# A change to a kernel

A Trainium2 kernel in Tile for eight cores. Each change is traced through the code before it is run; then its result is given, and at the end why.

## The inputs

From the reference program:

~~~python
D_MODEL = 1024
BATCH = 1
SEQ = 2048
DEPTH = 1
GRID_W = 64
NA_HEADS = 8
NA_HEAD_DIM = 64
NA_WIDTH = NA_HEADS * NA_HEAD_DIM
NA_ROWS = 8
NA_COLS = 16
RET_HEADS = 4
RET_QK_DIM = 64
RET_V_DIM = 2 * RET_QK_DIM
RET_QK_WIDTH = RET_HEADS * RET_QK_DIM
RET_V_WIDTH = RET_HEADS * RET_V_DIM
RET_CHUNK = 128
ROPE_BASE = 10000.0
MIX_WIDTH = NA_WIDTH + RET_V_WIDTH
IN_WIDTH = 3 * NA_WIDTH + 2 * RET_QK_WIDTH + 2 * RET_V_WIDTH
D_FF = 4 * D_MODEL
EPS = 1e-6
NEG = -1e30
kernel_name = 'hybrid_natten_retention_encoder'
F32 = jnp.float32
_drawn_inputs = setup_float32
def setup_float32(seed: int = 0) -> dict:
    key = jax.random.key(0)
    ks = jax.random.split(key, 12)
    base_decay = -(5.0 + jnp.arange(RET_HEADS, dtype=F32)) * float(np.log(2.0))
    x = jax.random.normal(ks[0], (BATCH, SEQ, D_MODEL), F32)
    w_in = jax.random.normal(ks[1], (DEPTH, D_MODEL, IN_WIDTH), F32) * D_MODEL ** -0.5
    w_out = jax.random.normal(ks[2], (DEPTH, MIX_WIDTH, D_MODEL), F32) * MIX_WIDTH ** -0.5
    na_rpb = jax.random.normal(ks[3], (DEPTH, NA_HEADS, 2 * NA_ROWS - 1, 2 * NA_COLS - 1), F32) * 0.02
    ret_decay_fwd = base_decay[None] + 0.05 * jax.random.normal(ks[4], (DEPTH, RET_HEADS), F32)
    ret_decay_bwd = base_decay[None] + 0.05 * jax.random.normal(ks[5], (DEPTH, RET_HEADS), F32)
    ret_norm_gain = 1.0 + 0.02 * jax.random.normal(ks[6], (DEPTH, RET_V_WIDTH), F32)
    norm_mix = 1.0 + 0.02 * jax.random.normal(ks[7], (DEPTH, D_MODEL), F32)
    norm_mlp = 1.0 + 0.02 * jax.random.normal(ks[8], (DEPTH, D_MODEL), F32)
    w_up = jax.random.normal(ks[9], (DEPTH, D_MODEL, D_FF), F32) * D_MODEL ** -0.5
    w_down = jax.random.normal(ks[10], (DEPTH, D_FF, D_MODEL), F32) * D_FF ** -0.5
    norm_final = 1.0 + 0.02 * jax.random.normal(ks[11], (D_MODEL,), F32)
    return {'x': x, 'w_in': w_in, 'w_out': w_out, 'na_rpb': na_rpb,
            'ret_decay_fwd': ret_decay_fwd, 'ret_decay_bwd': ret_decay_bwd,
            'ret_norm_gain': ret_norm_gain, 'norm_mix': norm_mix, 'norm_mlp': norm_mlp,
            'w_up': w_up, 'w_down': w_down, 'norm_final': norm_final}
def setup_float32(seed=0):
    import zlib
    import numpy as np
    out = dict(_drawn_inputs(seed))
    spreads = {}
    factors = {'na_rpb': 45.176,
     'ret_norm_gain': 6.505,
     'norm_mix': 3.152,
     'norm_mlp': 10.913,
     'norm_final': 7.988}
    for name, (base, spread) in spreads.items():
        noise = np.random.default_rng([zlib.crc32(name.encode()), seed]).standard_normal(out[name].shape)
        drawn = base * np.exp(spread * noise) if base else spread * noise
        out[name] = __import__('jax').numpy.asarray(drawn.astype(out[name].dtype))
    for name, factor in factors.items():
        out[name] = (out[name] * factor).astype(out[name].dtype)
    return out
def setup_inputs():
    return {k: jnp.asarray(v).astype(jnp.bfloat16) for k, v in setup_float32(0).items()}
~~~

## The kernel

This version passes the check below.

~~~python
import numpy as np
import ml_dtypes
import concourse.bass as bass
import concourse.tile as tile
from concourse import mybir
from concourse.libnrt import (PhysicalAddress, get_dma_mask_from_physical,
                               logical_to_physical_core_id)
F32 = mybir.dt.float32
BF16 = mybir.dt.bfloat16
ALU = mybir.AluOpType
ACTF = mybir.ActivationFunctionType
GROUPS = [list(range(8))]
NEG = -1e30
EPS = 1e-6
PADF, TW, HW_ = 32, 40, 672
def input_shard_spec():
    return {"x": (None, ("core_a", "core_b", "hbm"), None)}
def _row0(core, t):
    return 3 if core == 0 else 0 if core == 7 else 2 * t
def _consts():
    bf = ml_dtypes.bfloat16
    eye = np.eye(128, dtype=np.float32)
    flip = eye.reshape(4, 32, 128)[:, ::-1].reshape(128, 128)
    ident = np.concatenate([eye, flip], 1).astype(bf)
    mask = np.zeros((8, 2, 2, 2, 2, 32, 9, 40), np.float32)
    for c in range(8):
        for t in range(2):
            for hf in range(2):
                for ri in range(2):
                    rs = min(max(4 * c + 2 * t + ri - 4, 0), 24)
                    gr = 4 * c - 4 + _row0(c, t) + np.arange(9)
                    rv = (gr >= rs) & (gr < rs + 8)
                    cq = 32 * hf + np.arange(32)
                    lo = np.clip(cq - 8, 0, 48)
                    kc = 24 * hf + np.arange(40)
                    cv = (kc[None] >= lo[:, None]) & (kc[None] < lo[:, None] + 16)
                    ok = (rv[None, :, None] & cv[:, None, :])[::-1]
                    mask[c, t, hf, ri] = np.where(ok, 0.0, NEG)[None]
    mask = mask.reshape(8, 2, 2, 128, 360).transpose(0, 3, 1, 2, 4).astype(bf)
    pos = np.arange(2048, dtype=np.float64)
    inv = 1.0 / (10000.0 ** (np.arange(0, 64, 2) / 64.0))
    ang = pos[:, None] * inv[None]
    cs = np.stack([np.cos(ang), np.sin(ang)], 1)
    rope = np.stack([cs, cs * 0.125], 1).astype(np.float32)
    rope = rope.reshape(8, 2, 128, 2, 2, 32).transpose(0, 2, 1, 3, 4, 5).reshape(8, 128, 256)
    i = np.arange(128)
    ri_ = np.maximum(i[None, :] - i[:, None], 0)
    rj_ = np.maximum(i[:, None] - i[None, :], 0)
    cols = np.zeros((128, 16), np.float32)
    cols[:, 0], cols[:, 1] = i + 1, 128 - i
    cols[:, 2], cols[:, 3] = 127 - i, i
    f = i < 64
    cols[:, 4] = np.where(f, 128, 0)
    cols[:, 5] = np.where(f, 0, 128)
    cols[:, 6] = f
    cols[:, 7] = ~f
    cols[:, 8] = -0.5
    cols[:, 9], cols[:, 10] = 255 - i, 128 + i
    cst = np.concatenate([ri_, rj_, cols], 1).astype(np.float32)
    em = np.zeros((8, 128, 2, 8), np.float32)
    for c in range(8):
        for s in range(8):
            if s < c:
                em[c, :64, 0, s] = 256 * (c - 1 - s)
                em[c, :64, 1, s] = 1
            if s > c:
                em[c, 64:, 0, s] = 256 * (s - c - 1)
                em[c, 64:, 1, s] = 1
    percore = np.concatenate([rope, em.reshape(8, 128, 16)], 2).astype(np.float32)
    return ident, mask, cst, percore
def _chip_info(cache, arm):
    rank = arm.logical % 8
    key = (arm.node_id_4, arm.logical - rank)
    if key not in cache:
        pas = [PhysicalAddress.from_phys(logical_to_physical_core_id(key[1] + r, arm.node_id_4), node_id=arm.node_id_4)
               for r in range(8)]
        mask = 0xFFFF
        for a in pas:
            for b in pas:
                mask &= get_dma_mask_from_physical(a.phys, b.phys)
        cache[key] = (pas, mask)
    pas, mask = cache[key]
    assert pas[rank] == arm.pa
    return rank, pas, mask
NENG = 8
def kernel(tc, ins, outs):
    nc = tc.nc
    x, w_in, w_out, w_up, w_down = ins["x"], ins["w_in"], ins["w_out"], ins["w_up"], ins["w_down"]
    out = outs[0]
    ident_np, mask_np, cst_np, percore_np = _consts()
    ident_d = nc.inline_tensor(ident_np, name="identc")
    mask_d = nc.inline_tensor(mask_np, name="maskc")
    cst_d = nc.inline_tensor(cst_np, name="cstc")
    percore_d = nc.inline_tensor(percore_np, name="percorec")
    pid = nc.partition_id()
    first, last = (8 - pid) >> 3, (pid + 1) >> 3
    row0 = (first * 3, first + 2 - last * 2)
    POOL = mybir.EngineType.Pool
    cache = {}
    from contextlib import ExitStack
    with ExitStack() as es:
        cp = es.enter_context(tc.tile_pool(name="cp", bufs=1))
        wp = es.enter_context(tc.tile_pool(name="wp", bufs=7))
        psA = es.enter_context(tc.tile_pool(name="psA", bufs=4, space=bass.MemoryType.PSUM))
        psB = es.enter_context(tc.tile_pool(name="psB", bufs=2, space=bass.MemoryType.PSUM))
        psC = es.enter_context(tc.tile_pool(name="psC", bufs=2, space=bass.MemoryType.PSUM))
        dp = es.enter_context(tc.tile_pool(name="dp", bufs=1, space=bass.MemoryType.DRAM))
        es.enter_context(tc.manual_schedule(engines={POOL, mybir.EngineType.SP}))
        ees = es.enter_context(ExitStack())
        ep = ees.enter_context(tc.tile_pool(name="ep", bufs=1))
        wk = ees.enter_context(tc.tile_pool(name="wk", bufs=2))
        wk3 = ees.enter_context(tc.tile_pool(name="wk3", bufs=4))
        KEEP = {"gmf", "ident", "gmix", "xt", "fing", "junk", "mT", "epst", "xs", "hT", "diag"}
        def T(shape, dt, name):
            return (cp if name in KEEP else ep).tile(shape, dt, name=name)
        def PS(pool, tag, cols=512, dt=F32):
            return pool.tile([128, cols], dt, name=tag, tag=tag)
        head = ExitStack()
        head.enter_context(tc.manual_schedule())
        nc.scalar.preload_act_table_set("natural_log_exp_and_others")
        xt = T([128, 2, 1024], BF16, "xt")
        xv = x[0].rearrange("(t p) d -> p t d", p=128)
        nc.sync.dma_start(out=xt[:, 0, :], in_=xv[:, 0, :])
        nc.scalar.dma_start(out=xt[:, 1, :], in_=xv[:, 1, :])
        wv = w_in[0].rearrange("(k p) n -> p k n", p=128)
        def wtile():
            return wp.tile([128, 8, 512], BF16, name="wch", tag="wch")
        identt = T([128, 256], BF16, "ident")
        nc.sync.dma_start(out=identt[:], in_=ident_d[:])
        ident, flip = identt[:, 0:128], identt[:, 128:256]
        gmix = T([128, 16], BF16, "gmix")
        gmf = T([128, 8], F32, "gmf")
        nc.scalar.dma_start(out=gmix[:, 0:8], in_=ins["norm_mix"][0].rearrange("(k p) -> p k", p=128))
        w_g = {}
        for g in (1, 3, 2, 0, 4, 5):
            w_g[g] = wtile()
        for hh in range(2):
            nc.sync.dma_start(out=w_g[1][:, :, hh * 256:(hh + 1) * 256], in_=wv[:, :, 512 + hh * 256:512 + (hh + 1) * 256])
        epst = T([128, 1], F32, "epst")
        rps = T([8, HW_], BF16, "rps")
        nc.vector.memset(rps[:], 0.0)
        nc.vector.memset(epst[:], EPS)
        nc.gpsimd.dma_start(
            out=rps[:, PADF:PADF + 600].rearrange("h (r c) -> h r c", c=TW)[:, :, 0:31],
            in_=ins["na_rpb"][0])
        kwin = T([128, 12, 4, 64], BF16, "kwin")
        vw = [T([120, 2, 3, 520], BF16, f"vw{t}") for t in range(2)]
        sall = T([128, 8, 512], BF16, "sall")
        ces = ExitStack()
        cc = ces.enter_context(tc.collective(replica_groups=GROUPS, shared_outs=[kwin[:], vw[0][:], vw[1][:], sall[:]], sems=4))
        ksem, vsem, vsem1, ssem = cc.sems
        cst = T([128, 272], F32, "cst")
        nc.gpsimd.dma_start(out=cst[:], in_=cst_d[:])
        rpd = dp.tile([8, HW_], BF16, name="rpd")
        nc.gpsimd.dma_start(out=rpd[:], in_=rps[:])
        brw = [T([128, 4, 368], BF16, f"brw{t}") for t in range(2)]
        def load_brw(t):
            first_row = row0[t] + (3 - 2 * t)
            for ri in range(2):
                for par in range(2):
                    base = rpd[par:par + 1, bass.ds((first_row - ri) * TW + (PADF + 15 - 8 - 31), 8)]
                    src = bass.AP(tensor=base.tensor, offset=base.offset, ap=[[1, 32], [2 * HW_, 4], [1, 368]])
                    p0 = ri * 64 + par * 32
                    nc.sync.dma_start(out=brw[t][p0:p0 + 32, :, :], in_=src)
        for g in (3, 2):
            nc.gpsimd.memset(w_g[g][:, 0, 0:1], 0.0)
            nc.sync.dma_start(out=w_g[g][:], in_=wv[:, :, g * 512:(g + 1) * 512])
            if g == 3:
                load_brw(0)
        z12 = T([128, 12], BF16, "z12")
        nc.gpsimd.dma_start(out=z12[:, 0:4], in_=ins["ret_decay_fwd"][0:1, :].broadcast_to([128, 4]))
        nc.gpsimd.dma_start(out=z12[:, 4:8], in_=ins["ret_decay_bwd"][0:1, :].broadcast_to([128, 4]))
        pcs = T([128, 272], F32, "pcs")
        nc.gpsimd.dma_start(out=pcs[:], in_=percore_d[bass.ds(pid, 1), :, :].rearrange("o p f -> (o p) f"))
        mT = T([128, 8, 256], BF16, "mT")
        vt = T([128, 2, 8, 65], BF16, "vt")
        nc.gpsimd.memset(vt[:], 1.0)
        qz = T([128, 4, 2, 4, 2, 32], BF16, "qz")
        nc.gpsimd.memset(qz[:], 0.0)
        kvm = T([128, 2, 512], BF16, "kvm")
        qpad = T([128, 2, 2, 2, 128], BF16, "qpad")
        mask = T([128, 2, 2, 360], BF16, "mask")
        nc.gpsimd.dma_start(out=mask[:], in_=mask_d[bass.ds(pid, 1), :, :, :, :].rearrange("o p t h f -> (o p) t h f"))
        bias = T([128, 4, 4, 360], BF16, "bias")
        hT = T([128, 8, 256], BF16, "hT")
        ss = T([128, 2], F32, "ss")
        rstd = T([128, 2], F32, "rstd")
        xs = T([128, 2, 1024], BF16, "xs")
        junk = T([128, 1024], BF16, "junk")
        def transpose_1024(src, dst, t, goff, split=False):
            for h2 in range(2):
                pt = PS(psC, "pt", 1024, BF16)
                for k in range(4):
                    c0 = (4 * h2 + k) * 128
                    nc.tensor.transpose(pt[:, k * 128:(k + 1) * 128], src[:, c0:c0 + 128], ident[:])
                if split and h2 == 1:
                    for k in range(4):
                        nc.scalar.activation(out=dst[:, 4 + k, t * 128:(t + 1) * 128], in_=pt[:, k * 128:(k + 1) * 128], func=ACTF.Copy,
                                             scale=gmf[:, 4 + k:5 + k])
                    continue
                ks = slice(4 * h2, 4 * h2 + 4)
                nc.vector.tensor_tensor(out=dst[:, ks, t * 128:(t + 1) * 128], in0=pt[:, 0:512].rearrange("p (k c) -> p k c", k=4),
                                        in1=gmix[:, goff + 4 * h2:goff + 4 * h2 + 4].unsqueeze(2).broadcast_to([128, 4, 128]), op=ALU.mult)
        for t in range(2):
            nc.scalar.activation(out=junk[:], in_=xt[:, t, :], func=ACTF.Square, accum_out=ss[:, t:t + 1])
            nc.scalar.activation(out=rstd[:, t:t + 1], in_=ss[:, t:t + 1], func=ACTF.Ln, scale=1.0 / 1024, bias=epst[:])
            nc.scalar.activation(out=rstd[:, t:t + 1], in_=rstd[:, t:t + 1], func=ACTF.Exp, scale=-0.5)
            nc.vector.tensor_scalar(out=xs[:, t, :], in0=xt[:, t, :], scalar1=rstd[:, t:t + 1], scalar2=None, op0=ALU.mult)
        nc.vector.tensor_copy(out=gmf[:], in_=gmix[:, 0:8])
        for t in range(2):
            transpose_1024(xs[:, t, :], hT, t, 0, split=True)
        lg = T([128, 12], F32, "lg")
        nc.vector.tensor_copy(out=z12[0:64, 8:12], in_=z12[0:64, 0:4])
        nc.vector.tensor_copy(out=z12[64:128, 8:12], in_=z12[64:128, 4:8])
        nc.scalar.activation(out=lg[:], in_=z12[:], func=ACTF.Exp)
        nc.scalar.activation(out=lg[:], in_=lg[:], func=ACTF.Ln, scale=-1.0, bias=1.0)
        xz = T([128, 3, 4, 2], F32, "xz")
        for j, c in enumerate((256, 257, 265, 259, 258, 266)):
            nc.vector.tensor_scalar(out=xz[:, j // 2, :, j % 2], in0=lg[:, 4 * (j % 2):4 * (j % 2) + 4], scalar1=cst[:, c:c + 1],
                                    scalar2=None, op0=ALU.mult)
        a01 = T([128, 2, 4], F32, "a01")
        for j in range(2):
            nc.vector.tensor_scalar(out=a01[:, j, :], in0=lg[:, 8:12], scalar1=cst[:, 260 + j:261 + j], scalar2=None, op0=ALU.mult)
        nc.scalar.activation(out=xz[:], in_=xz[:], func=ACTF.Exp)
        nc.scalar.activation(out=a01[:], in_=a01[:], func=ACTF.Exp)
        dmat = T([128, 4, 128], F32, "dmat")
        raw = T([128, 2, 2, 4, 2, 32], F32, "raw")
        dtmp = raw[:, 0].rearrange("p q h c d -> p (q h c d)").rearrange("p (h e) -> p h e", h=4)
        for dst, c0, l0 in ((dmat[:], 0, 0), (dtmp, 128, 4)):
            nc.gpsimd.tensor_tensor(out=dst, in0=cst[:, c0:c0 + 128].unsqueeze(1).broadcast_to([128, 4, 128]),
                                    in1=lg[:, l0:l0 + 4].unsqueeze(2).broadcast_to([128, 4, 128]), op=ALU.mult)
        nc.gpsimd.tensor_tensor(out=dmat[:], in0=dmat[:], in1=dtmp, op=ALU.add)
        wst = T([128, 4, 8], F32, "wst")
        nc.vector.tensor_tensor(out=wst[:], in0=pcs[:, 256:264].unsqueeze(1).broadcast_to([128, 4, 8]),
                                in1=lg[:, 8:12].unsqueeze(2).broadcast_to([128, 4, 8]), op=ALU.mult)
        qkr = T([128, 2, 2, 4, 64], BF16, "qkr")
        qx = T([128, 2, 4, 2, 64], BF16, "qx")
        kz = T([128, 2, 4, 2, 64], BF16, "kz")
        rope = pcs[:, 0:256].rearrange("p (t q c d) -> p t q c d", t=2, q=2, c=2)
        kzb = T([128, 2, 4, 64], BF16, "kzb")
        def rope_part(eng, kind, dst):
            m = T([128, 4, 2, 4, 32], F32, f"ropem{kind}")
            cosb = rope[:, :, kind, 0, :].unsqueeze(2).broadcast_to([128, 2, 4, 32])
            sinb = rope[:, :, kind, 1, :].unsqueeze(2).broadcast_to([128, 2, 4, 32])
            x1, x2 = raw[:, :, kind, :, 0, :], raw[:, :, kind, :, 1, :]
            eng.tensor_tensor(out=m[:, 0], in0=x1, in1=cosb, op=ALU.mult)
            eng.tensor_tensor(out=m[:, 1], in0=x2, in1=sinb, op=ALU.mult)
            yield 0
            eng.tensor_tensor(out=m[:, 2], in0=x1, in1=sinb, op=ALU.mult)
            eng.tensor_tensor(out=m[:, 3], in0=x2, in1=cosb, op=ALU.mult)
            yield 0
            qv = qkr[:, kind].rearrange("p t h (c d) -> p t h c d", c=2)
            eng.tensor_tensor(out=qv[:, :, :, 0, :], in0=m[:, 0], in1=m[:, 1], op=ALU.subtract)
            eng.tensor_tensor(out=qv[:, :, :, 1, :], in0=m[:, 2], in1=m[:, 3], op=ALU.add)
            yield 0
            for t in range(2):
                eng.tensor_tensor(
                    out=dst[:, t], in0=qkr[:, kind, t].unsqueeze(2).broadcast_to([128, 4, 2, 64]),
                    in1=xz[:, kind * (1 + t)].unsqueeze(3).broadcast_to([128, 4, 2, 64]), op=ALU.mult)
                if kind == 1:
                    eng.tensor_tensor(out=kzb[:, t], in0=qkr[:, 1, t], in1=xz[:, 2 - t, :, t].unsqueeze(2).broadcast_to([128, 4, 64]), op=ALU.mult)
                yield 0
        def featmajor(g, f2):
            pa = PS(psA, "pa")
            for fi in range(2):
                f = f2 * 2 + fi
                for k in range(8):
                    nc.tensor.matmul(pa[:, fi * 256:(fi + 1) * 256], lhsT=w_g[g][:, k, f * 128:(f + 1) * 128], rhs=hT[:, k, :],
                                     start=(k == 0), stop=(k == 7))
            return pa
        def tokmajor(g, t):
            pa = PS(psA, "pa")
            for k in range(8):
                nc.tensor.matmul(pa[:], lhsT=hT[:, k, t * 128:(t + 1) * 128], rhs=w_g[g][:, k, :], start=(k == 0), stop=(k == 7))
            return pa
        kown = T([128, 4, 4, 64], BF16, "kown")
        for f2 in range(2):
            pav = featmajor(1, f2)[:].rearrange("p (a r c) -> p a r c", a=2, r=4)
            nc.scalar.copy(out=kown[:, :, f2 * 2:f2 * 2 + 2, :].rearrange("p r a c -> p a r c"), in_=pav)
            nc.vector.tensor_copy(out=kwin[:, 4:8, f2 * 2:f2 * 2 + 2, :].rearrange("p r a c -> p a r c"), in_=pav)
        for arm in tc.SwitchCoreId([POOL], n=512):
            rank, pas, msk = _chip_info(cache, arm)
            to = ((8, pas[(rank - 1) % 8]), (0, pas[(rank + 1) % 8]))
            assert bin(msk).count("1") == NENG
            cc.remote_dma_fused([bass.RemoteDMATransfer(
                dma_engine_mask=msk, srcs=[kown[:]],
                dsts=[bass.Dst(kwin[:, r:r + 4], rid=p.rid, pnc=p.pnc, write_sem=ksem.sem) for r, p in to])])
        nc.gpsimd.memset(w_g[0][:, 0, 0:1], 0.0)
        nc.sync.dma_start(out=w_g[0][:], in_=wv[:, :, 0:512])
        load_brw(1)
        nc.sync.dma_start(out=w_g[4][:], in_=wv[:, :, 4 * 512:5 * 512])
        nc.scalar.activation(out=wst[:], in_=wst[:], func=ACTF.Exp)
        nc.vector.tensor_tensor(out=wst[:], in0=wst[:], in1=pcs[:, 264:272].unsqueeze(1).broadcast_to([128, 4, 8]), op=ALU.mult)
        diag = T([128, 32, 128], BF16, "diag")
        def mkdiag(lo, hi):
            nc.gpsimd.tensor_tensor(out=diag[:, lo:hi], in0=ident.unsqueeze(1).broadcast_to([128, hi - lo, 128]),
                                    in1=wst[:].rearrange("p h s -> p (h s)")[:, lo:hi].unsqueeze(2).broadcast_to([128, hi - lo, 128]), op=ALU.mult)
        nc.gpsimd.memset(qpad[:], 0.0)
        nc.gpsimd.memset(kvm[:], 0.0)
        mkdiag(0, 32)
        for t in range(2):
            pa = tokmajor(3, t)
            nc.scalar.copy(out=raw[:, t].rearrange("p q h c d -> p (q h c d)"), in_=pa[:])
        nc.scalar.activation(out=dmat[:], in_=dmat[:], func=ACTF.Exp)
        for _ in rope_part(nc.vector, 1, kz):
            pass
        for t in range(2):
            pa = tokmajor(2, t)
            nc.scalar.copy(out=vt[:, t, :, 0:64], in_=pa[:].rearrange("p (h d) -> p h d", h=8))
        for arm in tc.SwitchCoreId([POOL], n=512):
            rank, pas, msk = _chip_info(cache, arm)
            for t, sem in ((0, vsem), (1, vsem1)):
                pieces = []
                for lr in range(4):
                    for hf in range(2):
                        src = vt[(lr % 2) * 64 + 24 * hf:(lr % 2) * 64 + 24 * hf + 40, lr // 2].rearrange("p h d -> p (h d)")
                        dsts = []
                        for dd in (-1, 0, 1):
                            to = (rank + dd) % 8
                            k = 4 + lr - 4 * dd - _row0(to, t)
                            if 0 <= k < 9:
                                dsts.append(bass.Dst(vw[t][(k % 3) * 40:(k % 3) * 40 + 40, hf, k // 3, :], rid=pas[to].rid, pnc=pas[to].pnc, write_sem=sem.sem))
                        if dsts:
                            pieces.append(([bass.Src(src)], dsts))
                cc.remote_dma_fused([bass.RemoteDMATransfer(dma_engine_mask=msk, pieces=pieces)])
        def add_bias(eng, u):
            t, hf = divmod(u, 2)
            eng.tensor_tensor(out=bias[:, u], in0=brw[t][:, :, 8 - 8 * hf:368 - 8 * hf],
                              in1=mask[:, t, hf].unsqueeze(1).broadcast_to([128, 4, 360]), op=ALU.add)
        nc.gpsimd.memset(w_g[5][:, 0, 0:1], 0.0)
        nc.sync.dma_start(out=w_g[5][:], in_=wv[:, :, 5 * 512:6 * 512])
        cc.wait_inc(ksem, 2 * NENG, acquire=[kwin[:, 0:4], kwin[:, 8:12]])
        cc.wait_inc(vsem, 3 * NENG, acquire=[vw[0][:]])
        cc.wait_inc(vsem1, 3 * NENG, acquire=[vw[1][:]])
        for _ in rope_part(nc.gpsimd, 0, qx):
            pass
        retg = T([128, 512], BF16, "retg")
        nc.gpsimd.dma_start(out=retg[:], in_=ins["ret_norm_gain"][0:1, :].broadcast_to([128, 512]))
        fing = T([128, 1024], BF16, "fing")
        nc.gpsimd.dma_start(out=gmix[:, 8:16], in_=ins["norm_mlp"][0].rearrange("(k p) -> p k", p=128))
        nc.gpsimd.dma_start(out=fing[:], in_=ins["norm_final"][:].unsqueeze(0).broadcast_to([128, 1024]))
        add_bias(nc.vector, 0)
        add_bias(nc.vector, 1)
        for f2 in range(2):
            pa = featmajor(0, f2)
            for par in range(2):
                for fi in range(2):
                    s = slice(par * 64, par * 64 + 64)
                    o = qz[s, f2 * 2 + fi, :, :, par, :]
                    i_ = pa[s, fi * 256:(fi + 1) * 256].rearrange("p (r h c) -> p h r c", r=4, h=2)[:, :, :, ::-1]
                    nc.scalar.activation(out=o, in_=i_, func=ACTF.Copy, scale=0.125)
        def tokmajor_steps(g, t):
            pa = PS(psA, "pa")
            for k in range(8):
                nc.tensor.matmul(pa[:], lhsT=hT[:, k, t * 128:(t + 1) * 128], rhs=w_g[g][:, k, :], start=(k == 0), stop=(k == 7))
                if k % 2 == 1 and k < 7:
                    yield 520
            return pa
        def s_copy(dst, pa):
            nc.scalar.copy(out=dst, in_=pa[:])
            yield
        rv = T([128, 2, 512], BF16, "rv")
        def f_rv(t):
            pa = yield from tokmajor_steps(4, t)
            side.append(s_copy(rv[:, t, :], pa))
            yield 520
        ssend = T([128, 4, 128], BF16, "ssend")
        wo = []
        wov = w_out[0].rearrange("(k p) n -> p k n", p=128)
        def f_states():
            pk, pc = PS(psA, "pa"), PS(psA, "pa")
            for h in range(4):
                hs = slice(h * 128, (h + 1) * 128)
                for t in range(2):
                    nc.tensor.matmul(pk[:, hs], lhsT=kz[:, t, h].rearrange("p d e -> p (d e)"), rhs=rv[:, t, hs], start=(t == 0), stop=(t == 1))
            for t in range(2):
                for h in range(4):
                    hs = slice(h * 128, (h + 1) * 128)
                    nc.tensor.matmul(pc[t * 64:t * 64 + 64, hs], lhsT=kzb[:, t, h], rhs=rv[:, t, hs], start=True, stop=True)
            side.append(s_ssend(pk, pc))
            yield 1000
        def s_ssend(pk, pc):
            nc.scalar.copy(out=ssend[:].rearrange("p h e -> p (h e)"), in_=pk[:])
            nc.scalar.copy(out=kvm[0:64, 1, :], in_=pc[0:64, :])
            nc.vector.tensor_copy(out=kvm[64:128, 0, :], in_=pc[64:128, :])
            i1 = cc.remote_dma_broadcast_einops(sall[:], ssend[:].rearrange("p h e -> p (h e)"), remote_sem=ssem, repeat="R p f -> S p R f")
            for g in range(2):
                wt = wtile()
                nc.gpsimd.memset(wt[:, 0, 0:1], 0.0)
                nc.sync.dma_start(out=wt[:], in_=wov[:, :, g * 512:(g + 1) * 512])
                wo.append(wt)
            cc.wait_inc(ssem, i1, acquire=[sall[:]])
            yield
        gate = T([128, 2, 512], BF16, "gate")
        def f_gate(t):
            pa = yield from tokmajor_steps(5, t)
            side.append(s_gate(t, pa))
            yield 520
        def s_gate(t, pa):
            th = wk.tile([128, 512], F32, name="th")
            rg = wk.tile([128, 512], BF16, name="rg")
            sg = wk.tile([128, 512], BF16, name="sg")
            nc.scalar.activation(out=th[:], in_=pa[:], func=ACTF.Exp, scale=-1.0)
            nc.vector.tensor_tensor(out=rg[:], in0=pa[:], in1=retg[:], op=ALU.mult)
            yield
            nc.vector.tensor_scalar(out=th[:], in0=th[:], scalar1=1e18, scalar2=None, op0=ALU.min)
            yield
            nc.scalar.activation(out=th[:], in_=th[:], func=ACTF.Ln, bias=1.0)
            nc.scalar.activation(out=sg[:], in_=th[:], func=ACTF.Exp, scale=-1.0)
            nc.gpsimd.tensor_tensor(out=gate[:, t, :], in0=rg[:], in1=sg[:], op=ALU.mult)
            yield
        kTr = T([128, 2, 2, 128], BF16, "kTr")
        qxT = T([128, 2, 4, 128], BF16, "qxT")
        qxa = T([128, 2, 4, 128], BF16, "qxa")
        at = T([128, 2, 4, 128], BF16, "at")
        def s_intra(t):
            pt = PS(psA, "pa", 1024, BF16)
            for j in range(4):
                nc.tensor.transpose(pt[:, j * 128:(j + 1) * 128],
                                    qkr[:, j // 2, t, 2 * (j % 2):2 * (j % 2) + 2, :].rearrange("p a d -> p (a d)"), ident[:])
            yield
            ptv = pt[:, 0:256].rearrange("p (a c) -> p a c", a=2)
            for par in range(2):
                s = slice(par * 64, par * 64 + 64)
                nc.vector.tensor_copy(out=qpad[s, t, :, par, :], in_=ptv[s])
            nc.vector.tensor_copy(out=kTr[:, t].rearrange("p a c -> p (a c)"), in_=pt[:, 256:512])
            pt = PS(psA, "pa", 1024, BF16)
            for h in range(4):
                nc.tensor.transpose(pt[:, h * 128:(h + 1) * 128], qx[:, t, h].rearrange("p a d -> p (a d)"), ident[:])
            yield
            nc.scalar.copy(out=qxT[:, t].rearrange("p a c -> p (a c)"), in_=pt[:, 0:512])
            nc.gpsimd.tensor_tensor(out=qxa[:, t], in0=qxT[:, t],
                                    in1=a01[:, 1 - t, :].unsqueeze(2).broadcast_to([128, 4, 128]), op=ALU.mult)
            s_ps = PS(psA, "pa")
            for h in range(4):
                nc.tensor.matmul(s_ps[:, h * 128:(h + 1) * 128], lhsT=kTr[:, t, h // 2, :], rhs=qpad[:, t, h // 2, h % 2, :], start=True, stop=True)
            yield
            nc.vector.tensor_tensor(out=at[:, t].rearrange("p a c -> p (a c)"), in0=s_ps[:], in1=dmat[:].rearrange("p a c -> p (a c)"), op=ALU.mult)
            yield
        stx = T([128, 512], BF16, "stx")
        def f_combine():
            pst = PS(psA, "pa")
            for h in range(4):
                hs = slice(h * 128, (h + 1) * 128)
                for s in range(8):
                    nc.tensor.matmul(pst[:, hs], lhsT=diag[:, h * 8 + s, :], rhs=sall[:, s, hs], start=(s == 0), stop=(s == 7))
                yield 600
            side.append(s_stx(pst))
        def s_stx(pst):
            nc.scalar.copy(out=stx[:, 0:256], in_=pst[:, 0:256])
            nc.vector.tensor_copy(out=stx[:, 256:512], in_=pst[:, 256:512])
            yield
        mixr = T([128, 2, 512], BF16, "mixr")
        def s_retout(t):
            po = PS(psA, "pa")
            for h in range(4):
                hs = slice(h * 128, (h + 1) * 128)
                nc.tensor.matmul(po[:, hs], lhsT=at[:, t, h, :], rhs=rv[:, t, hs], start=True, stop=False)
                nc.tensor.matmul(po[:, hs], lhsT=qxT[:, t, h, :], rhs=kvm[:, t, hs], start=False, stop=False)
                nc.tensor.matmul(po[:, hs], lhsT=qxa[:, t, h, :], rhs=stx[:, hs], start=False, stop=True)
            yield
            bs = wk.tile([128, 4, 6], F32, name="bs")
            ba = wk.tile([128, 4, 2], F32, name="ba")
            for h in range(4):
                nc.vector.bn_stats(out=bs[:, h, :], in_=po[:, h * 128:(h + 1) * 128])
            for h in range(4):
                nc.vector.bn_aggr(out=ba[:, h, :], in_=bs[:, h, :])
            rst = wk.tile([128, 4], F32, name="rst")
            nc.scalar.activation(out=rst[:], in_=ba[:, :, 1], func=ACTF.Ln, bias=epst[:])
            nc.scalar.activation(out=rst[:], in_=rst[:], func=ACTF.Exp, scale=-0.5)
            nmu = wk.tile([128, 4], F32, name="nmu")
            nc.vector.scalar_tensor_tensor(out=nmu[:], in0=ba[:, :, 0], scalar=-1.0, in1=rst[:], op0=ALU.mult, op1=ALU.mult)
            yr = wk.tile([128, 512], BF16, name="yr")
            for h in range(4):
                hs = slice(h * 128, (h + 1) * 128)
                if h < 2:
                    nc.vector.tensor_scalar(out=yr[:, hs], in0=po[:, hs], scalar1=ba[:, h, 0:1], scalar2=rst[:, h:h + 1], op0=ALU.subtract, op1=ALU.mult)
                else:
                    nc.scalar.activation(out=yr[:, hs], in_=po[:, hs], func=ACTF.Identity, scale=rst[:, h:h + 1], bias=nmu[:, h:h + 1])
            nc.vector.tensor_tensor(out=mixr[:, t, :], in0=yr[:], in1=gate[:, t, :], op=ALU.mult)
            yield
            yield
            pt = PS(psC, "pt", 1024, BF16)
            for j in range(4):
                nc.tensor.transpose(pt[:, j * 128:(j + 1) * 128], mixr[:, t, j * 128:(j + 1) * 128], ident[:])
            yield
            if t == 0:
                nc.vector.tensor_copy(out=mT[:, 4:8, t * 128:(t + 1) * 128], in_=pt[:, 0:512].rearrange("p (j c) -> p j c", j=4))
            else:
                nc.scalar.copy(out=mT[:, 4:8, t * 128:(t + 1) * 128], in_=pt[:, 0:512].rearrange("p (j c) -> p j c", j=4))
            yield
        side = []
        ro = [s_retout(t) for t in range(2)]
        def finish(*gens):
            for g in gens:
                for _ in g:
                    pass
        def all_fillers():
            yield from f_rv(0)
            yield WAIT
            yield from f_rv(1)
            yield WAIT
            yield from f_states()
            i0, i1 = s_intra(0), s_intra(1)
            side.append(i0)
            side.append(i1)
            yield WAIT
            yield from f_gate(0)
            yield WAIT
            finish(i0, i1)
            yield from f_combine()
            yield WAIT
            side.append(ro[0])
            g1 = f_gate(1)
            yield next(g1)
            yield next(g1)
            yield WAIT
            yield from g1
            yield WAIT
            side.append(ro[1])
            yield WAIT
            load_wu(5)
            outproj(0, 0)
            yield WAIT
            outproj(0, 1)
            yield WAIT
        mixn = T([128, 4, 256], BF16, "mixn")
        rrec = T([128, 4, 4], F32, "rrec")
        S, P, PV, PT, PE_ = {}, {}, {}, {}, {}
        def na_scores(i):
            u, pr = divmod(i, 4)
            t, hf = divmod(u, 2)
            S[i] = PS(psB, "ps", 360)
            nc.tensor.matmul(S[i][:].rearrange("p (r c) -> p r c", r=9),
                             lhsT=qz[:, pr, hf, 2 * t:2 * t + 2].rearrange("p r a c -> p (r a c)"),
                             rhs=kwin[:, bass.ds(row0[t], 9), pr, 24 * hf:24 * hf + 40], start=True, stop=True)
        def na_softmax(i):
            sn = wk.tile([128, 360], F32, name="sn")
            nm = wk.tile([128, 1], F32, name="nm")
            nc.vector.tensor_tensor_reduce(out=sn[:], in0=S[i][:], in1=bias[:, i // 4, i % 4, :], scale=-1.0, scalar=3e38,
                                           op0=ALU.add, op1=ALU.min, accum_out=nm[:])
            P[i] = wk3.tile([128, 360], BF16, name="p")
            nc.scalar.activation(out=P[i][:], in_=sn[:], func=ACTF.Exp, scale=-1.0, bias=nm[:])
        def na_transpose(j):
            PT[j] = PS(psC, "pt", 1024, BF16)
            for a in range(2):
                for b in range(3):
                    c0 = a * 384 + b * 128
                    nc.tensor.transpose(PT[j][0:120, c0:c0 + 128], P[2 * j + a][:, b * 120:(b + 1) * 120], ident[:])
        def na_evac(j):
            PE_[j] = wk3.tile([120, 2, 12, 32], BF16, name="pT")
            i_ = PT[j][0:120, 0:768].rearrange("p (e a c) -> p a e c", a=2, e=12)
            if j % 2 == 0:
                nc.vector.tensor_copy(out=PE_[j][:], in_=i_)
            else:
                nc.scalar.copy(out=PE_[j][:], in_=i_)
        def na_pv(i):
            u, pr = divmod(i, 4)
            t, hf = divmod(u, 2)
            if pr == 0:
                PV[0] = PS(psA, "pa")
            for b in range(3):
                for par in range(2):
                    h = 2 * pr + par
                    nc.tensor.matmul(PV[0][par * 64:par * 64 + 64, pr * 65:(pr + 1) * 65],
                                     lhsT=PE_[i // 2][:, par, (i % 2) * 6 + 2 * b:(i % 2) * 6 + 2 * b + 2, :].rearrange("p e c -> p (e c)"),
                                     rhs=vw[t][:, hf, b, h * 65:(h + 1) * 65], start=(b == 0), stop=(b == 2))
            if pr == 3:
                pvv = PV[0][:, 0:260].rearrange("p (h d) -> p h d", h=4)
                rr = rrec[:, u, :]
                nc.vector.reciprocal(out=rr, in_=pvv[:, :, 64])
                nc.vector.tensor_tensor(out=mixn[:, u].rearrange("p (h d) -> p h d", h=4), in0=pvv[:, :, 0:64],
                                        in1=rr.unsqueeze(2).broadcast_to([128, 4, 64]), op=ALU.mult)
        def na_mT(u):
            t, hf = divmod(u, 2)
            pt = PS(psC, "pt", 1024, BF16)
            for pr in range(4):
                for par in range(2):
                    s = slice(par * 64, par * 64 + 64)
                    nc.tensor.transpose(pt[s, pr * 64:(pr + 1) * 64], mixn[s, u, pr * 64:(pr + 1) * 64], flip[s, s])
            nc.scalar.copy(out=mT[:, 0:4, t * 128:(t + 1) * 128].rearrange("p j (r h c) -> p j r h c", r=2, h=2)[:, :, :, hf, :],
                           in_=pt[:, 0:256].rearrange("p (j r c) -> p j r c", j=4, r=2))
        WAIT = 1e6
        work = all_fillers()
        def sides():
            for g in list(side):
                if next(g, "end") == "end":
                    side.remove(g)
        def fill(q):
            got = 0
            while got < q:
                cost = next(work, None)
                if cost is None:
                    return
                got += cost
        wuv = w_up[0].rearrange("(k p) n -> p k n", p=128)
        wu = []
        def load_wu(n):
            for g in range(len(wu), n):
                wt = wtile()
                nc.sync.dma_start(out=wt[:], in_=wuv[:, :, g * 512:(g + 1) * 512])
                wu.append(wt)
        x1, h2T = xs, hT
        def outproj(t, g):
            pa = PS(psA, "pa")
            for k in (4, 5, 6, 7, 0, 1, 2, 3):
                nc.tensor.matmul(pa[:], lhsT=mT[:, k, t * 128:(t + 1) * 128], rhs=wo[g][:, k, :], start=(k == 4), stop=(k == 3))
            nc.vector.tensor_tensor(out=x1[:, t, g * 512:(g + 1) * 512], in0=pa[:], in1=xt[:, t, g * 512:(g + 1) * 512], op=ALU.add)
        uA = diag[:].rearrange("p (f a) c -> p f (a c)", a=2)
        uB = []
        def ut(f):
            return uA[:, f] if f < 16 else uB[0][:, f - 16]
        def up_half(c, t):
            pu = PS(psB, "ps", 512)
            for fi in range(4):
                for k in range(8):
                    nc.tensor.matmul(pu[:, fi * 128:(fi + 1) * 128], lhsT=wu[c][:, k, fi * 128:(fi + 1) * 128],
                                     rhs=h2T[:, k, t * 128:(t + 1) * 128], start=(k == 0), stop=(k == 7))
            ur = wk.tile([128, 512], BF16, name="rg")
            nc.scalar.activation(out=ur[:], in_=pu[:], func=ACTF.Relu)
            nc.vector.tensor_tensor(out=uA[:, 4 * c:4 * c + 4, t * 128:(t + 1) * 128], in0=ur[:].rearrange("p (f c) -> p f c", f=4),
                                    in1=ur[:].rearrange("p (f c) -> p f c", f=4), op=ALU.mult)
        head.close()
        loop = ExitStack()
        loop.enter_context(tc.manual_schedule(engines={POOL, mybir.EngineType.SP, mybir.EngineType.PE}))
        for j in range(10):
            if j < 8:
                na_scores(2 * j)
                na_scores(2 * j + 1)
            if j >= 2:
                na_evac(j - 2)
            if j < 8:
                na_softmax(2 * j)
                na_softmax(2 * j + 1)
            if j in (1, 3):
                add_bias(nc.vector, 2 + j // 2)
            sides()
            if 1 <= j < 9:
                na_transpose(j - 1)
            if j >= 2:
                na_pv(2 * j - 4)
                na_pv(2 * j - 3)
            fill(1e6)
            sides()
            if j in (4, 6, 8):
                na_mT(j // 2 - 2)
        fill(1e9)
        finish(*ro)
        na_mT(3)
        outproj(1, 0)
        transpose_1024(x1[:, 0, :], h2T, 0, 8)
        outproj(1, 1)
        for c in range(3):
            up_half(c, 0)
        side.clear()
        ces.close()
        loop.close()
        ees.close()
        ep = es.enter_context(tc.tile_pool(name="lp", bufs=1, reuse_waits="tile"))
        wk = es.enter_context(tc.tile_pool(name="lwk", bufs=2, reuse_waits="tile"))
        ss2 = T([128, 2], F32, "ss2")
        r2 = T([128, 2], F32, "r2")
        uB.append(T([128, 16, 256], BF16, "uB"))
        ybuf = dp.tile([2, 2, 8, 128, 512], BF16, name="ybuf")
        def stats2(t):
            nc.scalar.activation(out=junk[:], in_=x1[:, t, :], func=ACTF.Square, accum_out=ss2[:, t:t + 1])
            nc.vector.tensor_scalar(out=r2[:, t:t + 1], in0=ss2[:, t:t + 1], scalar1=1.0 / 1024, scalar2=EPS, op0=ALU.mult, op1=ALU.add)
            nc.vector.reciprocal(out=r2[:, t:t + 1], in_=r2[:, t:t + 1])
        load_wu(8)
        wdv = w_down[0].rearrange("(g k p) n -> g p k n", p=128, k=4)
        wd = []
        for g in range(8):
            wt = ep.tile([128, 4, 1024], BF16, name=f"wd{g}")
            nc.sync.dma_start(out=wt[:], in_=wdv[g])
            wd.append(wt)
        transpose_1024(x1[:, 1, :], h2T, 1, 8)
        for c in range(3):
            up_half(c, 1)
        for f2 in range(6, 16):
            pu = PS(psB, "ps", 512)
            for fi in range(2):
                f = f2 * 2 + fi
                for k in range(8):
                    nc.tensor.matmul(pu[:, fi * 256:(fi + 1) * 256], lhsT=wu[f // 4][:, k, (f % 4) * 128:(f % 4 + 1) * 128],
                                     rhs=h2T[:, k, :], start=(k == 0), stop=(k == 7))
            ur = wk.tile([128, 512], BF16, name="ur")
            nc.scalar.activation(out=ur[:], in_=pu[:], func=ACTF.Relu)
            dst = uA[:, f2 * 2:f2 * 2 + 2] if f2 < 8 else uB[0][:, f2 * 2 - 16:f2 * 2 - 14]
            nc.vector.tensor_tensor(out=dst.rearrange("p a c -> p (a c)"), in0=ur[:], in1=ur[:], op=ALU.mult)
            if f2 in (7, 8):
                stats2(f2 - 7)
        x2 = T([128, 2, 1024], F32, "x2")
        y = T([128, 2, 2, 512], BF16, "y")
        ss3 = T([128, 2, 2], F32, "ss3")
        rs3 = T([128, 2], F32, "rs3")
        ovg = [out[0].rearrange("(r t p) d -> t r p d", t=2, p=128)[:, :, :, g * 512:(g + 1) * 512] for g in range(2)]
        with tc.collective(replica_groups=GROUPS, shared_outs=[ybuf[:]], sems=6) as cc:
            for t in range(2):
                for g in range(2):
                    gs = slice(g * 512, (g + 1) * 512)
                    pa = PS(psA, "pa")
                    for k in range(32):
                        nc.tensor.matmul(pa[:], lhsT=ut(k)[:, t * 128:(t + 1) * 128], rhs=wd[k // 4][:, k % 4, gs],
                                         start=(k == 0), stop=(k == 31))
                    nc.vector.scalar_tensor_tensor(out=x2[:, t, gs], in0=pa[:], scalar=r2[:, t:t + 1],
                                                   in1=x1[:, t, gs], op0=ALU.mult, op1=ALU.add)
                    nc.scalar.activation(out=junk[:, gs], in_=x2[:, t, gs], func=ACTF.Square, accum_out=ss3[:, t, g:g + 1])
                nc.vector.tensor_tensor(out=rs3[:, t:t + 1], in0=ss3[:, t, 0:1], in1=ss3[:, t, 1:2], op=ALU.add)
                nc.scalar.activation(out=rs3[:, t:t + 1], in_=rs3[:, t:t + 1], func=ACTF.Ln, scale=1.0 / 1024, bias=epst[:])
                nc.scalar.activation(out=rs3[:, t:t + 1], in_=rs3[:, t:t + 1], func=ACTF.Exp, scale=-0.5)
                for g in range(2):
                    gs = slice(g * 512, (g + 1) * 512)
                    nc.vector.scalar_tensor_tensor(out=y[:, t, g], in0=x2[:, t, gs], scalar=rs3[:, t:t + 1], in1=fing[:, gs], op0=ALU.mult, op1=ALU.mult)
                parts = [(g, p0, p0 + 64) for g in range(2) for p0 in (0, 64)] if t else [(g, 0, 128) for g in range(2)]
                sm = cc.sems[2 * t:2 * t + len(parts)]
                for arm in tc.SwitchCoreId([POOL], n=512):
                    rank, pas, msk = _chip_info(cache, arm)
                    for j, (g, p0, p1) in enumerate(parts):
                        cc.remote_dma(ybuf[t, g, rank, p0:p1], y[p0:p1, t, g], remote_sem=sm[j], pid=pas[0].pnc, routing_id=pas[0].rid, dma_engine_mask=msk)
                    if rank == 0:
                        for j, (g, p0, p1) in enumerate(parts):
                            cc.wait_inc(sm[j], 8 * NENG, acquire=[ybuf[t, g, :, p0:p1]])
                with tc.If(pid == 0):
                    for g, p0, p1 in parts:
                        nc.sync.dma_start(out=ovg[g][t, :, p0:p1], in_=ybuf[t, g, :, p0:p1])
~~~

## The check

Each version is built for the chip and then run in the instruction-level simulator with its race detector on. The run must end, and the outputs must be finite and agree with the reference within bounds. A version can fail by a data race, a semaphore race, a deadlock, NaN or inf, wrong values, a read of memory that it has not written, or a refusal by the build. The simulator fills memory that was never written with NaN and refuses most reads of bytes that still belong to an earlier tile. Tile gives a tile its slot at its first write; tiles of one tag take their slots in the order in which the code first writes them, while other ready work may be reordered; a deadlock over slots is found when the kernel is built. The race detector takes semaphore waits and drains, with what follows from them, as order. Queue order serves between TensorE's matmuls and transposes, except in the row-tile case below; on another engine it does not order a compute instruction's write after an earlier compute instruction's read, whatever the distance. It also counts as data races, when nothing orders them, two engines on one PSUM bank and 32-partition quadrant, reads included; two matmuls from different row tiles of one tiling mode into one bank and quadrant; and two Pool instructions in which different Q7 cores both read or both write the same 16 partitions, the cores being counted from each operand's start partition. A wait on an engine's compute instruction covers its earlier compute instructions. Most reads of SBUF or PSUM bytes last written under another tensor's name are refused, padding included.

## Change 1, to the kernel above

~~~diff
--- before.py
+++ after.py
@@ -505,19 +505,22 @@
             side.append(i0)
             side.append(i1)
             yield WAIT
-            yield from f_gate(0)
-            yield WAIT
+            g0 = f_gate(0)
+            yield next(g0)
+            yield next(g0)
             finish(i0, i1)
             yield from f_combine()
             yield WAIT
             side.append(ro[0])
+            yield from g0
+            yield WAIT
             g1 = f_gate(1)
             yield next(g1)
             yield next(g1)
-            yield WAIT
+            yield next(g1)
+            yield WAIT
+            side.append(ro[1])
             yield from g1
-            yield WAIT
-            side.append(ro[1])
             yield WAIT
             load_wu(5)
             outproj(0, 0)
@@ -634,12 +637,12 @@
                 na_softmax(2 * j + 1)
             if j in (1, 3):
                 add_bias(nc.vector, 2 + j // 2)
-            sides()
             if 1 <= j < 9:
                 na_transpose(j - 1)
             if j >= 2:
                 na_pv(2 * j - 4)
                 na_pv(2 * j - 3)
+            sides()
             fill(1e6)
             sides()
             if j in (4, 6, 8):
~~~

### Trace

1. The hunks in order.
 - Filler hunk, part 1: `g0 = f_gate(0)` is advanced twice, then `finish(i0, i1)` and `f_combine()` follow in the same segment. One WAIT goes. This touches tag "pa" (psA, 4 banks).
 - Part 2: `side.append(ro[0])` now precedes `yield from g0`.
 - Part 3: `g1` is advanced three times before WAIT, and `side.append(ro[1])` now precedes `yield from g1`.
 - Loop hunk: the first `sides()` moves from before `na_transpose`/`na_pv` to after them.

2. Segments. `fill(1e6)` runs until a WAIT is consumed, so each trip j takes one segment.
 - j=0: rv(0). j=1: rv(1). j=2: states, plus i0 and i1 appended.
 - j=3: two steps of g0, `finish`, combine.
 - j=4: ro[0] appended, rest of g0. j=5: three steps of g1.
 - j=6: ro[1] appended, rest of g1. j=7: `load_wu(5)` and `outproj(0, 0)`. j=8: `outproj(0, 1)`. j=9: the generator ends.
 - `f_gate` yields after k=1, 3, 5 and once more after `side.append(s_gate(t, pa))`. Two steps therefore emit k=0..3.

3. Can psA block PE with g0's bank held open?
 - j=2: PV[0] is open. pk and pc are read by `s_ssend`, which runs before i0 in the second `sides()`. Then the two s_intra pt tiles open, making three.
 - j=3: `na_pv(2)` and `na_pv(3)` finish PV[0], and its reads are emitted. The first `sides()` swaps each s_intra pt for its second, leaving two open. g0's pa makes three.
 - `finish` first emits i0's qxT copy and then allocates s_ps, so three again; i1 likewise. Then pst opens beside g0, giving two.
 - j=4: `na_pv(4)` opens PV[0] beside g0, and ro[0]'s po makes three.
 - Never more than three tiles wait on readers emitted later, so four banks suffice on these trips.

4. Are the inputs of the earlier `f_combine` ready? `sall` is acquired by `cc.wait_inc(ssem, i1, acquire=[sall[:]])` in `s_ssend`, emitted at j=2, one trip ahead. `diag` is written before the loop by `mkdiag(0, 32)`. `s_stx` is appended at the end of j=3's fill, and the closing `sides()` emits both copies into `stx` at once. The generators i0 and i1, already exhausted by `finish`, return "end" and are removed. Nothing breaks here.

5. Is `gate[:, 0]` written before `s_retout(0)` reads it? After j=4's fill, `side` is [ro[0], s_gate(0)], in that order.
 - j=4, second `sides()`: ro[0] step 1 emits the po matmuls. s_gate(0) step 1 emits `th` Exp and `rg`.
 - j=5, first `sides()`: ro[0] step 2 runs from the first yield through bn_stats, `rst`, `yr`, and `nc.vector.tensor_tensor(out=mixr[:, t, :], in0=yr[:], in1=gate[:, t, :], op=ALU.mult)`. Only after it does s_gate(0) step 2 emit the `min`.
 - j=5, second `sides()`: ro[0] step 3 is the empty second yield. s_gate(0) step 3 emits Ln, Exp and `nc.gpsimd.tensor_tensor(out=gate[:, t, :], ...)`.
 So the read of `gate[:, 0, :]` is emitted before its only write.

6. Could something else fill `gate` earlier, or could dependency tracking turn the order round? The tile is made by `gate = T([128, 2, 512], BF16, "gate")`. No memset touches it, and `s_gate` is its sole writer. Dependencies follow program order, so the later Pool write becomes a write-after-read behind `mixr`. At the time of the read, `gate` has not had even a first write, which is what gives a tile its slot.
 Before the change, s_gate(0) was appended at j=3 and finished in j=4's second `sides()`, while ro[0] step 2 came at j=6. The change removes that lead.

7. ro[1] repeats it. It is appended at j=6 ahead of s_gate(1). Step 2 of ro[1] runs in j=7's first `sides()`, while `gate[:, 1]` is written in j=7's second.

8. Remaining places.
 - `outproj(0, 0)` at j=7 reads `mT[:, 4:8]`, written by ro[0] step 5 in j=6's second `sides()`. It also reads `mT[:, 0:4]` from `na_mT(0)` at j=4 and `na_mT(1)` at the end of j=6. Both precede it.
 - `load_wu(5)` at j=7: the thirteenth "wch" tile reuses the slot of `w_g[5]`, whose last matmul is emitted at j=6. That closes.

9. Weighing. The psA count, the combine inputs and the weight slots all hold. The `gate` fault is in the emitted order and is met on every schedule: `mixr` for t=0 consumes bytes that this kernel has not yet written. The expected failure is a refused read of unwritten memory. NaN onward into `mixr` is a lesser possibility, should the read itself go through.

Verdict before the run: it reads memory that it has not written, or goes out of bounds (chance of passing: 3 in 100).

### Result

The version read memory that it had not written, or went out of bounds.

~~~text
concourse.bass_interp.WorkerFailure: Worker process crashed during simulation: 1 (exit code 1), 2 (exit code 1), 3 (exit code 1), 4 (exit code 1), 5 (exit code 1), 6 (exit code 1), 7 (exit code 1)
Worker 1 raised RuntimeError: Attempt to read data for sbuf tensor gate_1968 (id: 57) accessed memory that's uninitialized
(The other workers' errors are in this exception's `raised`, and on stderr.)
~~~

## Trying a fix

Step 5 found this fault, and step 7 its repeat for t=1. `gate_1968` in worker 1's message is the tile `gate`, read by the `mixr` multiply of `s_retout` before the sole writer in `s_gate`. Both appends need reversing, and `s_gate` must finish one step sooner.

~~~diff
--- before.py
+++ after.py
@@ -405,5 +405,4 @@
             yield
             nc.vector.tensor_scalar(out=th[:], in0=th[:], scalar1=1e18, scalar2=None, op0=ALU.min)
-            yield
             nc.scalar.activation(out=th[:], in_=th[:], func=ACTF.Ln, bias=1.0)
             nc.scalar.activation(out=sg[:], in_=th[:], func=ACTF.Exp, scale=-1.0)
@@ -512,6 +511,6 @@
             yield from f_combine()
             yield WAIT
+            yield from g0
             side.append(ro[0])
-            yield from g0
             yield WAIT
             g1 = f_gate(1)
@@ -520,6 +519,6 @@
             yield next(g1)
             yield WAIT
+            yield from g1
             side.append(ro[1])
-            yield from g1
             yield WAIT
             load_wu(5)
~~~

At j=5 and j=7 the first `sides()` now emits the `gate` write in step 2 of `s_gate`, then step 2 of `s_retout`. The `ro` steps keep their trips, so `mT[:, 4:8]` for t=0 is still written at j=6, before `outproj(0, 0)`. At most three "pa" tiles stay open, and `ro`'s "pt" beside one NA "pt" fills psC's two banks without exceeding them. The remaining risk is a fault hidden until now. Chance of passing: 90 in 100.

The patched version passed the check.

The run confirms the patch, though not on a chip. It cures the fault and gives up the change's two append orders and one pause in `s_gate`; the rest stays. No run tested a hunk alone. "`s_gate` must finish one step sooner" is false: with the appends reversed, a `yield` moved from after the `mixr` product to before it would also put the write first, by the code; this is untested. "Both appends need reversing" is false too: with both of the first two `yield`s of `s_gate` dropped, its write would come in its step 1, in the second `sides()` of j=4 and j=6, before the reads in the first of j=5 and j=7, whatever the append order; this is untested as well.

## Why change 1 failed

Tile tracks dependencies in the order in which the code emits instructions, so a write emitted after a read cannot serve it.

In the kernel before the change, `s_gate(0)` was appended at j=3 and wrote in j=4's second `sides()`, while `ro[0]` read in j=6's first. For t=1 the lead was one call: the write came in j=7's second `sides()`, the read in j=8's first.

A chip (not run) would multiply `yr` by whatever bytes lay there, so the result would be harmed.

The trace in hindsight. The trace's forecast was right and by the real cause. Step 5 decided it by counting generator steps, and step 6 closed the way out by finding no other writer.

Step 3 has one slip, "so three again; i1 likewise": after i0 is finished, i1's `s_ps` and g0's `pa` are two open tiles, not three. The peak of three stands.

Step 7's second fault, `gate[:, 1]`, is true of the code; the patched version cures it by the dropped `yield` and the second reversed append. Step 9's other prospect, NaN passing into `mixr`, is settled: the read itself was refused.

To carry over. When generators stepped from a shared list are appended in a new order, count the yields of each up to its write and its read of a shared tile, and check that the write is emitted first, including the order within one pass over the list.
